# A change to a kernel

A Trainium2 kernel in Tile for eight cores. Each change is traced through the code before it is run; then its result is given, and at the end why.

## The inputs

From the reference program:

~~~python
D_MODEL = 1024
BATCH = 1
SEQ = 256
DEPTH = 1
DEC_BATCH = 1
DEC_SEQ = 512
PAST_LEN = 128
PLE_DIM = 256
N_ATTN_HEADS = 8
ATTN_HEAD_DIM = 64
ATTN_WIDTH = N_ATTN_HEADS * ATTN_HEAD_DIM
DILATED_PATTERNS = ((128, 1), (512, 4), (2048, 16))
REL_BUCKETS = 32
REL_MAX_DISTANCE = 1024
SSD_HEADS = 8
SSD_HEAD_DIM = 64
SSD_INNER = SSD_HEADS * SSD_HEAD_DIM
SSD_GROUPS = 2
SSD_STATE = 128
SSD_CONV = 5
SSD_CHUNK = 128
CONV_DIM = SSD_INNER + 2 * SSD_GROUPS * SSD_STATE
MIX_WIDTH = ATTN_WIDTH + SSD_INNER
IN_PROJ = 3 * ATTN_WIDTH + SSD_INNER + CONV_DIM + 2 * SSD_HEADS
PROJ_SPLITS = (ATTN_WIDTH, 2 * ATTN_WIDTH, 3 * ATTN_WIDTH, 3 * ATTN_WIDTH + SSD_INNER, 3 * ATTN_WIDTH + SSD_INNER + CONV_DIM)
N_EXPERTS = 16
EXPERT_FF = 2816
CAPACITY_FACTOR = 2
EPS = 1e-6
kernel_name = 'hybrid_dilated_ssd_expert_choice_encoder'
_drawn_inputs = setup_float32
def setup_float32(seed: int = 0) -> dict:
    key = jax.random.key(0)
    ks = jax.random.split(key, 24)
    f32 = jnp.float32
    nrm = lambda k, shape, scale: jax.random.normal(k, shape, f32) * scale
    gain = lambda k, shape: 1.0 + 0.05 * jax.random.normal(k, shape, f32)
    dt0 = jnp.exp(jax.random.uniform(ks[10], (DEPTH, 2, SSD_HEADS), f32, math.log(1e-3), math.log(1e-1)))
    return {
        'x_prompt': nrm(ks[0], (BATCH, SEQ, D_MODEL), 1.0),
        'x_sample': nrm(ks[1], (DEC_BATCH, DEC_SEQ, D_MODEL), 1.0),
        'p_prompt': nrm(ks[2], (DEPTH, BATCH, SEQ, PLE_DIM), 1.0),
        'p_sample': nrm(ks[3], (DEPTH, DEC_BATCH, DEC_SEQ, PLE_DIM), 1.0),
        'rel_bias': nrm(ks[4], (REL_BUCKETS, N_ATTN_HEADS), 0.2),
        'g_mix': gain(ks[5], (DEPTH, D_MODEL)),
        'w_in': nrm(ks[6], (DEPTH, D_MODEL, IN_PROJ), D_MODEL ** -0.5),
        'conv_w': nrm(ks[7], (DEPTH, SSD_CONV, CONV_DIM), SSD_CONV ** -0.5),
        'conv_b': nrm(ks[8], (DEPTH, CONV_DIM), 0.02),
        'dt_bias': dt0 + jnp.log(-jnp.expm1(-dt0)),
        'a_log': jnp.log(jax.random.uniform(ks[9], (DEPTH, 2, SSD_HEADS), f32, 1.0, 16.0)),
        'd_skip': gain(ks[11], (DEPTH, SSD_HEADS)),
        'g_ssd': gain(ks[12], (DEPTH, SSD_INNER)),
        'w_out': nrm(ks[13], (DEPTH, MIX_WIDTH, D_MODEL), MIX_WIDTH ** -0.5),
        'g_ffn': gain(ks[14], (DEPTH, D_MODEL)),
        'w_router': nrm(ks[15], (DEPTH, D_MODEL, N_EXPERTS), D_MODEL ** -0.5),
        'w_gate': nrm(ks[16], (DEPTH, N_EXPERTS, D_MODEL, EXPERT_FF), D_MODEL ** -0.5),
        'w_up': nrm(ks[17], (DEPTH, N_EXPERTS, D_MODEL, EXPERT_FF), D_MODEL ** -0.5),
        'w_down': nrm(ks[18], (DEPTH, N_EXPERTS, EXPERT_FF, D_MODEL), EXPERT_FF ** -0.5),
        'g_pg': gain(ks[19], (DEPTH, D_MODEL)),
        'w_pg': nrm(ks[20], (DEPTH, D_MODEL, D_MODEL), D_MODEL ** -0.5),
        'w_ple': nrm(ks[21], (DEPTH, PLE_DIM, D_MODEL), PLE_DIM ** -0.5),
        'g_ple': gain(ks[22], (DEPTH, D_MODEL)),
        'g_final': gain(ks[23], (D_MODEL,)),
    }
def setup_float32(seed=0):
    import zlib
    import numpy as np
    out = dict(_drawn_inputs(seed))
    spreads = {}
    factors = {'rel_bias': 3.078, 'd_skip': 2.88, 'g_pg': 7.25, 'g_ple': 2.845, 'conv_b': 3.048}
    for name, (base, spread) in spreads.items():
        noise = np.random.default_rng([zlib.crc32(name.encode()), seed]).standard_normal(out[name].shape)
        drawn = base * np.exp(spread * noise) if base else spread * noise
        out[name] = __import__('jax').numpy.asarray(drawn.astype(out[name].dtype))
    for name, factor in factors.items():
        out[name] = (out[name] * factor).astype(out[name].dtype)
    return out
def setup_inputs():
    return {k: jnp.asarray(v).astype(jnp.bfloat16) for k, v in setup_float32(0).items()}
~~~

## The kernel

This version passes the check below. Parts that the changes do not touch are left out, as marked.

~~~python
import math
import ml_dtypes
import numpy as np
import concourse.bass as bass
from concourse import mybir
BF = mybir.dt.bfloat16
F32 = mybir.dt.float32
ALU = mybir.AluOpType
ACT = mybir.ActivationFunctionType
AX = mybir.AxisListType
ALL = ("core_a", "core_b", "hbm")
GROUPS = [list(range(8))]
EPS = 1e-6
NEG = -30000.0
BASE = 16384
SLOT = 4096
# ... lines 17 to 33 left out
def _consts():
    p = np.arange(128)
    ident = np.eye(128)
# ... lines 37 to 46 left out
    cf = np.concatenate([ident, tri_incl, tri_strict, np.ones((128, 128)), mf, mb, iota, eps], 1)
# ... lines 48 to 55 left out
def kernel(tc, ins, outs):
    nc = tc.nc
    PE, V, S, G, SP = nc.tensor, nc.vector, nc.scalar, nc.gpsimd, nc.sync
    cbf_np, cf_np, oh_np = _consts()
    cbf_d = nc.inline_tensor(cbf_np, name="cbf_d")
    cf_d = nc.inline_tensor(cf_np, name="cf_d")
    oh_d = nc.inline_tensor(oh_np, name="oh_d")
    hank_d = nc.dram_tensor("hank_d", [1, 1024], BF)
    pid = SP.partition_id()
    grp = pid // 4
    w_in = ins["w_in"][0]
    wg_d, wu_d, wd_d = ins["w_gate"][0], ins["w_up"][0], ins["w_down"][0]
    with tc.sbuf_pool(name="arena", bufs=1) as ar, tc.psum_pool(name="ps", bufs=1) as pp, tc.manual_schedule():
        count = [0]
        def at(off, shape, dt, name):
            count[0] += 1
            assert off % 32 == 0
            return ar.tile(shape, dt, name=name, tag=f"{name}_{count[0]}", offset=off)
        class Region:
            def __init__(self, off, size):
                self.off, self.end = off, off + size
            def __call__(self, shape, dt, name):
                n = int(np.prod(shape[1:])) * (2 if dt == BF else 4)
                n = -(-n // 32) * 32
                o = self.off
                self.off += n
                assert self.off <= self.end, (name, self.off - self.end)
                return at(o, shape, dt, name)
# ... lines 84 to 92 stand in the diff
        ident, jx, ones, tie = cbf[:, 0:128], cbf[:, 128:256], cbf[:, 256:384], cbf[:, 384:896]
        blkc, nones = cbf[:, 896:900], cbf[:, 900:901]
# ... lines 95 to 107 stand in the diff
        last = []
        def wload(tile_ap, src):
            i = SP.dma_start(out=tile_ap, in_=src)
            if len(last) >= 4:
                tc.add_manual_dep(
                    i.ins, last[-4].ins.name,
                    mybir.DependencyInfo(mybir.DependencyClass.Sync, mybir.DependencyReason.DATA),
                    reason="short dma queue")
            last.append(i)
            return i
        order = []
# ... lines 119 to 132 stand in the diff
                    dh, f0 = c // 6, (c % 6) * 4
                    for j in range(2 if c % 6 < 5 else 1):
                        f = f0 + 2 * j
                        wload(t[:, 2 * j:2 * j + 2, :],
                              wd_d[e, f * 128:(f + 2) * 128, dh * 512:dh * 512 + 512].rearrange("(k p) d -> p k d", p=128))
                else:
                    src = wg_d if k == "g" else wu_d
                    t = at(o, [128, 8, 256], BF, "w" + k)
                    for h in range(2):
                        wload(t[:, h * 4:h * 4 + 4, :],
                              src[e, h * 512:(h + 1) * 512, c * 256:(c + 1) * 256].rearrange("(k p) f -> p k f", p=128))
                loaded[key] = t
        R0 = Region(slot(25), 12 * SLOT)
        xown = R0([96, 1024], BF, "xown")
        xT = at(slot(40), [128, 8, 8, 96], BF, "xT")
        RW = Region(slot(37), 3 * SLOT)
        wi = RW([128, 8, 578], BF, "wi")
        xn = RW([96, 1024], BF, "xn")
        wo = at(slot(43), [128, 8, 1024], BF, "wo")
        ohs = R0([33, 1024], BF, "ohs")
        hrow = R0([1, 1024], BF, "hrow")
        xTo = R0([128, 8, 96], BF, "xTo")
        rb = R0([33, 1], BF, "rb")
        cw = R0([6, 320], BF, "cw")
        hcol = R0([64, 8], BF, "hcol")
# ... lines 158 to 190 stand in the diff
        SP.dma_start(out=hcol[:], in_=ins["g_ssd"][0].rearrange("(r p) -> p r", p=64), allow_slow_non_contiguous=True)
        SP.dma_start(out=wrb[:], in_=ins["w_router"][0].rearrange("(k p) e -> p k e", p=128))
        for (p0, r0) in ((64, 0), (0, 512)):
            for h in range(2):
                wload(wo[p0:p0 + 64, h * 4:h * 4 + 4, :],
                      ins["w_out"][0][r0 + h * 256:r0 + h * 256 + 256, :].rearrange("(r p) d -> p r d", p=64))
        issue(17)
        S.preload_act_table_set("natural_log_exp_and_others")
        junk = R0([128, 1024], BF, "junk")
        hoff = R0.off
        hank = R0([128, 896], BF, "hank")
        with tc.collective(replica_groups=GROUPS, shared_outs=[xT[:]], sems=1, stream="x") as cc:
            S.activation(junk[0:96], xown[:], ACT.Square, accum_out=rst[0:96, 0:1])
            S.activation(rst[0:96, 1:2], rst[0:96, 0:1], ACT.Ln, bias=epsc[0:96], scale=1.0 / 1024)
            S.activation(rst[0:96, 1:2], rst[0:96, 1:2], ACT.Exp, scale=-0.5)
            V.tensor_scalar(xn[:], xown[:], rst[0:96, 1:2], None, ALU.mult)
            pt = ps("tp", BF)
            for k in range(8):
                PE.transpose(pt[:, k, 0:96], xn[:, k * 128:(k + 1) * 128], ident[0:96, 0:96])
            for h in range(2):
                s = slice(h * 4, h * 4 + 4)
                V.tensor_tensor(xTo[:, s, :], pt[:, s, 0:96], gcol[:, 0, s].unsqueeze(2).to_broadcast([128, 4, 96]), ALU.mult)
            for h in range(2):
                p_ = ps("pj")
                PE.matmul(p_[0:1, :], rb[:], ohs[:, h * 512:(h + 1) * 512], start=True, stop=True)
                S.copy(hrow[:, h * 512:(h + 1) * 512], p_[0:1, :])
            inc = cc.remote_dma_broadcast_einops(xT[:].rearrange("p r k f -> p r (k f)"), xTo[:].rearrange("p k f -> p (k f)"),
                                                 remote_sem=cc.sems[0], repeat="R p f -> S p R f")
            G.dma_start(out=hank_d[:, :], in_=hrow[:])
# ... lines 220 to 226 stand in the diff
        for m, (c0, n) in enumerate(((0, 128), (128, 128), (256, 64))):
            PE.transpose(ptw[0:n, m, 0:6], cw[:, c0:c0 + n], ident[0:6, 0:6])
        V.tensor_copy(cwT[:, 0:2, :], ptw[:, 0:2, 0:6])
        V.tensor_copy(cwT[0:64, 2, :], ptw[0:64, 2, 0:6])
        dg = R0([128, 3, 5, 128], BF, "dg")
        for m in range(3):
            n = 128 if m < 2 else 64
            for k in range(5):
                V.tensor_scalar(dg[0:n, m, k, 0:n], ident[0:n, 0:n], cwT[0:n, m, k:k + 1], None, ALU.mult)
        A = R0([128, 2], F32, "A")
        S.activation(A[:], scal[:, 2:4], ACT.Exp)
        seqs = ((0, 256, 0), (256, 512, 260))
        zoff = R0.off
        zr = R0([64, 768], BF, "zr")
        qoff = R0.off
        qT = R0([64, 768], BF, "qT")
        kT = R0([64, 768], BF, "kT")
        vt = R0([128, 6, 64], BF, "vt")
        dtc = R0([128, 2, 6], F32, "dtc")
        mixs = R0([128, 8, 96], BF, "mixs")
        mixa = R0([128, 8, 96], BF, "mixa")
        def xcols(si, k):
            return xT[:, :, k, 0:32] if si == 0 else xT[:, :, k, 32:96]
        def proj(c0, si):
            n = seqs[si][1]
            p_ = ps("pj")
            for k in range(8):
                PE.matmul(p_[:, 0:n], wi[:, k, c0:c0 + 128], xcols(si, k), start=k == 0, stop=k == 7)
# ... lines 255 to 257 left out
        for si in (1, 0):
            q0, n, b0 = seqs[si]
            p_ = ps("pj")
# ... lines 261 to 263 left out
        pv = ps("ac")
# ... lines 265 to 291 left out
        for si in (1, 0):
            q0, n, b0 = seqs[si]
            p_ = proj(384, si)
            V.tensor_scalar(qT[:, q0:q0 + n], p_[0:64, 0:n], 0.125, None, ALU.mult)
            S.copy(kT[:, q0:q0 + n], p_[64:128, 0:n])
        pc = ps("ac")
# ... lines 298 to 310 left out
        def attn_a(T):
            si = 0 if T < 2 else 1
            q0, n, b0 = seqs[si]
            t = T if si == 0 else T - 2
            p_ = ps("at")
            PE.matmul(p_[:, 0:n], qT[:, T * 128:(T + 1) * 128], kT[:, q0:q0 + n], start=True, stop=False)
            off = 384 - t * 128
            PE.matmul(p_[:, 0:n], jx, hank[:, off:off + n], start=False, stop=True)
            V.reduce_max(nm[:, T, 0:1], p_[:, 0:n], axis=AX.X, negate=True)
            E = E_[T % 2]
            S.activation(E[:, 0:n], p_[:, 0:n], ACT.Exp, bias=nm[:, T, 0:1], accum_out=nm[:, T, 1:2])
            V.reciprocal(nm[:, T, 1:2], nm[:, T, 1:2])
            V.tensor_scalar(E[:, 0:n], E[:, 0:n], nm[:, T, 1:2], None, ALU.mult)
        po = {}
        def attn_b(T):
            si = 0 if T < 2 else 1
            q0, n, b0 = seqs[si]
            nt, t0 = n // 128, q0 // 128
            t = T - t0
            if t == 0:
                po[si] = ps("ac")
            E, ET = E_[T % 2], ET_[T % 2]
            pe_ = ps("tp", BF)
            for j in range(nt):
                PE.transpose(pe_[:, j, :], E[:, j * 128:(j + 1) * 128], ident)
            (V.tensor_copy if T % 2 else S.copy)(ET[:, 0:nt, :], pe_[:, 0:nt, :])
            for j in range(nt):
                PE.matmul(po[si][64:128, t * 128:(t + 1) * 128], vt[:, t0 + j, :], ET[:, j, :], start=j == 0, stop=j == nt - 1)
            if t == nt - 1:
                o = mixs[64:128, :, 0:32] if si == 0 else mixs[64:128, :, 32:96]
                V.tensor_copy(o, po[si][64:128, 0:n].rearrange("p (c f) -> p c f", c=8))
        def rows(si):
            q0, n, b0 = seqs[si]
# ... lines 344 to 350 stand in the diff
            for t in range(nt):
                T = t0 + t
                blk = slice(t * 128, (t + 1) * 128)
                V.scalar_tensor_tensor(Df[:, 0, T, :], rw[0][:, blk], bia[:, 0, T:T + 1], mf, ALU.add, ALU.min)
                if t + 1 < nt:
                    S.activation(W[:, T, (t + 1) * 128:n], rw[0][:, (t + 1) * 128:n], ACT.Exp, bias=bia[:, 0, T:T + 1])
            for t in range(nt):
                T = t0 + t
                blk = slice(t * 128, (t + 1) * 128)
                V.scalar_tensor_tensor(Df[:, 1, T, :], rw[1][:, blk], bia[:, 1, T:T + 1], mb, ALU.subtract, ALU.max)
                if t > 0:
                    S.activation(W[:, T, 0:t * 128], rw[1][:, 0:t * 128], ACT.Exp, bias=bia[:, 1, T:T + 1], scale=-1.0)
        def proj_conv(m, si):
            q0, n, b0 = seqs[si]
            p_ = proj(m * 128, si)
            dst = xbp[:, m, b0 + 2:b0 + 2 + n]
            if m == 0:
                V.tensor_copy(dst, p_[:, 0:n])
            elif m == 1:
                S.copy(dst, p_[:, 0:n])
# ... lines 371 to 408 stand in the diff
        S.activation(zs[:], zr[:], ACT.Silu)
        for si in (1, 0):
            q0, n, b0 = seqs[si]
            for m, dst in ((0, BT), (1, CT), (2, xsT)):
                c = 128 if m < 2 else 64
                p_ = ps("pj")
                for k in range(5):
                    PE.matmul(p_[0:c, 0:n], dg[0:c, m, k, 0:c], xbp[0:c, m, b0 + k:b0 + k + n], start=k == 0, stop=k == 4)
                S.activation(dst[:, q0:q0 + n], p_[0:c, 0:n], ACT.Silu, bias=cwT[0:c, m, 5:6])
# ... lines 418 to 423 stand in the diff
        with tc.collective(replica_groups=GROUPS, shared_outs=[mixa[:]], sems=2, stream="mix") as cc:
            inc1 = cc.remote_dma_broadcast_einops(mixa[64:128], mixs[64:128], remote_sem=cc.sems[1], rearrange="R p S f -> S p R f")
            for si in (1, 0):
                q0, n, b0 = seqs[si]
                nt, t0 = n // 128, q0 // 128
                pcb = {}
                def cb(t):
                    pcb[t] = ps("at")
                    PE.matmul(pcb[t][:, 0:n], BT[:, (t0 + t) * 128:(t0 + t + 1) * 128], CT[:, q0:q0 + n], start=True, stop=True)
                cb(0)
                cb(1)
                px = ps("tp", BF)
                for t in range(nt):
                    PE.transpose(px[:, t, 0:64], xsT[:, (t0 + t) * 128:(t0 + t + 1) * 128], ident[0:64, 0:64])
                S.copy(xtok[:, t0:t0 + nt, :], px[:, 0:nt, 0:64])
                py = ps("ac")
                for t in range(nt):
# ... lines 441 to 452 stand in the diff
            cc.wait_inc(cc.sems[0], inc0, acquire=[mixa[0:64]])
        issue(3)
        RM = Region(RS, slot(37) - RS)
        hna = RM([128, 6, 1024], BF, "hna")
        affr = RM([128, 6, 2], F32, "affr")
        hn = RM([96, 1024], BF, "hn")
        sq = at(zoff, [64, 8, 96], BF, "sq")
        rbg = at(hoff, [64, 192], F32, "rbg")
        rnk = RM([128, 6, 2], F32, "rnk")
        rks = RM([128, 6, 2], F32, "rks")
        x1T = at(qoff, [128, 8, 96], F32, "x1T")
        RG = Region(slot(25) + 2048, RS - slot(25) - 2048)
        Gk = RG([128, 2, 1664], BF, "Gk")
# ... lines 466 to 471 stand in the diff
                for r in range(4):
                    PE.matmul(pg[0:64, g * 96:g * 96 + 96], ones[0:64, 0:64], sq[:, g * 4 + r, :], start=r == 0, stop=r == 3)
            S.activation(rbg[:], pg[0:64, 0:192], ACT.Ln, bias=epsc[0:64], scale=1.0 / 256)
            S.activation(rbg[:], rbg[:], ACT.Exp, scale=-0.5)
            for g in range(2):
# ... lines 477 to 499 stand in the diff
            V.reduce_max(rst[0:96, 6:7], pl[0:96, 0:16], axis=AX.X, negate=True)
            V.tensor_tensor(rst[0:96, 6:7], rst[0:96, 6:7], rs1, ALU.mult)
            S.activation(affo[:], pl[0:96, 0:16], ACT.Exp, bias=rst[0:96, 6:7], scale=rs1, accum_out=rst[0:96, 7:8])
            V.reciprocal(rst[0:96, 7:8], rst[0:96, 7:8])
            V.tensor_scalar(affo[:], affo[:], rst[0:96, 7:8], None, ALU.mult)
            V.tensor_scalar(hn[:, 0:512], x1[:, 0:512], rs1, None, ALU.mult)
            S.activation(hn[:, 512:1024], x1[:, 512:1024], ACT.Copy, scale=rs1)
            S.preload_act_table_set("silu_and_others")
            i0 = cc.remote_dma_broadcast_einops(affr[:], affo[:], remote_sem=cc.sems[0], rearrange="R (b a) (S e) -> S (R a) b e",
                                                sizes=dict(a=16, b=6, e=2))
# ... lines 510 to 515 stand in the diff
                for b in range(nb):
                    goff[b0 + b] = o
                    o += (nb - b) * 128
            for e in range(2):
                prs = {}
                for (b0, nb) in ((0, 2), (2, 4)):
                    prs[b0] = ps("at")
                    for b in range(nb):
                        PE.transpose(prs[b0][:, b * 128:(b + 1) * 128], affr[:, b0 + b, e:e + 1].to_broadcast([128, 128]), identf)
                for (b0, nb) in ((0, 2), (2, 4)):
                    for b in range(nb):
                        w = (nb - b) * 128
                        o = goff[b0 + b]
                        V.scalar_tensor_tensor(Gk[:, e, o:o + w], prs[b0][:, b * 128:nb * 128], affr[:, b0 + b, e:e + 1],
                                               tie[:, 0:w], ALU.subtract, ALU.is_gt, accum_out=rnk[:, b0 + b, e:e + 1])
                pcs = ps("ac")
                for (b0, nb) in ((0, 2), (2, 4)):
                    PE.matmul(pcs[:, b0:b0 + nb], ones, blkc[:, 0:nb], start=True, stop=False, skip_group_check=True)
                    for b1 in range(1, nb):
                        for b in range(b1):
                            o = goff[b0 + b] + (b1 - b) * 128
                            PE.matmul(pcs[:, b0 + b1:b0 + b1 + 1], Gk[:, e, o:o + 128], nones, start=False,
                                      stop=b1 == nb - 1 and b == b1 - 1, skip_group_check=True)
                V.tensor_tensor(rnk[:, :, e], rnk[:, :, e], pcs[:, 0:6], ALU.add)
# ... lines 540 to 543 left out
            cc.wait_inc(cc.sems[1], i1, acquire=[hna[:]])
            for (b0, nb, cap, off) in ((0, 2, 32, 0.0), (2, 4, 64, 32.0)):
                sl = slice(b0, b0 + nb)
                V.tensor_scalar(rks[:, sl, :], rnk[:, sl, :], float(cap), 1000.0, ALU.is_ge, ALU.mult)
                V.scalar_tensor_tensor(rks[:, sl, :], rnk[:, sl, :], off, rks[:, sl, :], ALU.add, ALU.add)
            for k2 in range(4):
                pd = ps("pj")
                pdv = pd[:, 0:384].rearrange("p (k e c) -> p k e c", k=2, e=2)
                for kk in range(2):
                    k = k2 * 2 + kk
                    for b in range(6):
                        lhs = hna[:, b, k * 128:(k + 1) * 128]
                        o, r = (pdv[:, kk, :, 0:32], ohP[:, b]) if b < 2 else (pdv[:, kk, :, 32:96], ohS[:, b - 2])
                        PE.matmul(o, lhs, r, start=b in (0, 2), stop=b in (1, 5))
                for kk in range(2):
                    k = k2 * 2 + kk
                    if kk:
                        V.tensor_scalar(xeT[:, k], pdv[:, kk], gff[:, k:k + 1], None, ALU.mult)
                    else:
                        S.activation(xeT[:, k], pdv[:, kk], ACT.Copy, scale=gff[:, k:k + 1])
# ... lines 564 to 569 stand in the diff
        sel = L([128, 2, 6, 96], BF, "sel")
        swt = L([96, 6, 8, 16], BF, "swt")
        sg_ = [L([128, 192], BF, "sg") for _ in range(3)]
        pin = L([96, 256], BF, "pin")
        pinT = L([128, 2, 96], BF, "pinT")
        gpb = L([96, 1024], BF, "gpb")
        gnb = L([96, 1024], BF, "gnb")
# ... lines 577 to 583 stand in the diff
        yea = [at(slot(16), [128, 6, 1024], BF, "yea0")]
        yea1 = [at(slot(19), [128, 6, 512], BF, "yea1a"), at(slot(21), [128, 6, 512], BF, "yea1b")]
        wple = at(slot(24), [128, 2, 1024], BF, "wple")
        wpg = at(slot(37), [128, 8, 1024], BF, "wpg")
        fin = at(slot(43), [96, 8, 1024], BF, "fin")
        def gate_up(e, c):
            wgt, wut = loaded["g", e, c], loaded["u", e, c]
            p_ = ps("pj")
            for u, w in ((0, wgt), (1, wut)):
                for f in range(2):
                    for k in range(8):
                        oo = (u * 2 + f) * 96
                        PE.matmul(p_[:, oo:oo + 96], w[:, k, f * 128:(f + 1) * 128], xeT[:, k, e, :], start=k == 0, stop=k == 7)
            sg = sg_[c % 3]
# ... lines 598 to 614 stand in the diff
                                affo[:, 2 * r + e:2 * r + e + 1], ALU.is_equal, ALU.mult)
            pt = ps("tp", BF)
# ... lines 617 to 628 stand in the diff
                PE.transpose(pt[:, k, 0:96], pin[:, k * 128:(k + 1) * 128], ident[0:96, 0:96])
            V.tensor_copy(pinT[:], pt[:, 0:2, 0:96])
            for h in range(2):
                p_ = ps("at")
                for k in range(2):
# ... lines 634 to 640 stand in the diff
            if c == 4:
# ... lines 642 to 701 stand in the diff
        SP.dma_start(out=outs[0][0].rearrange("(c t) d -> t c d", c=8), in_=fin[0:32])
        SP.dma_start(out=outs[1][0].rearrange("(c t) d -> t c d", c=8), in_=fin[32:96])
~~~

## The check

Each version is built for the chip and then run in the instruction-level simulator with its race detector on. The run must end, and the outputs must be finite and agree with the reference within bounds. A version can fail by a data race, a semaphore race, a deadlock, NaN or inf, wrong values, a read of memory that it has not written, or a refusal by the build. The simulator fills memory that was never written with NaN and refuses most reads of bytes that still belong to an earlier tile. Tile gives a tile its slot at its first write; tiles of one tag take their slots in the order in which the code first writes them, while other ready work may be reordered; a deadlock over slots is found when the kernel is built.

## Change 1, to the kernel above

~~~diff
--- before.py
+++ after.py
@@ -84,9 +84,8 @@
         def slot(i):
             return BASE + i * SLOT
         def ps(tag, dt=F32):
-            if dt == BF:
-                return pp.tile([128, 8, 128], BF, name=tag, tag=tag, bufs=2)
-            return pp.tile([128, 512], F32, name=tag, tag=tag, bufs=2)
+            shape = [128, 8, 128] if dt == BF else [128, 512]
+            return pp.tile(shape, dt, name=tag, tag=tag, bufs=1 if tag in ("ac", "tp") else 2)
         K = Region(0, BASE)
         cbf = K([128, 904], BF, "cbf")
         cf = K([128, 865], F32, "cf")
@@ -95,13 +94,15 @@
         identf, tri_i, tri_s, onesf = (cf[:, i * 128:(i + 1) * 128] for i in range(4))
         mf, mb = cf[:, 512:640], cf[:, 640:768]
         iota = cf[:, 768:864]
-        epsc = cf[:, 864:865]
+        epsc = K([128, 1], F32, "epsc")[:, 0:1]
         x1 = K([96, 1024], F32, "x1")
         affo = K([96, 16], F32, "affo")
         xeT = K([128, 8, 2, 96], BF, "xeT")
-        wr = K([128, 8, 16], F32, "wr")
+        x1Tg = K([128, 8, 96], F32, "x1Tg")
         gcol = K([128, 4, 8], BF, "gcol")
         gff = K([128, 8], F32, "gff")
+        gpf = K([128, 8], F32, "gpf")
+        scf = K([64, 1], F32, "scf")
         rst = K([128, 8], F32, "rst")
         rkr = K([96, 8, 2], F32, "rkr")
         half = K([128, 1], F32, "half")
@@ -119,14 +120,24 @@
         for e in range(2):
             for c in range(11):
                 order += [("g", e, c), ("u", e, c)]
+            if e:
+                order += [("p", 0, 0), ("q", 0, 0)]
             order += [("d", e, c) for c in range(12)]
         first = list(range(25)) + list(range(37, 47))
         cyc = list(range(16)) + [41, 42]
         loaded = {}
         def issue(n):
-            for key in order[len(loaded):len(loaded) + n]:
+            while n and order:
+                key = order.pop(0)
                 k, e, c = key
+                if k == "p":
+                    load_ple()
+                    continue
+                if k == "q":
+                    load_wpg(0)
+                    continue
                 i = len(loaded)
+                n -= 1
                 o = slot(first[i] if i < len(first) else cyc[(i - len(first)) % len(cyc)])
                 if k == "d":
                     t = at(o, [128, 4, 512], BF, "wd")
@@ -158,33 +169,36 @@
         hcf = R0([64, 8], F32, "hcf")
         scal = R0([128, 6], BF, "scal")
         wrb = R0([128, 8, 16], BF, "wrb")
+        wr = R0([128, 8, 16], F32, "wr")
         SP.dma_start(out=xown[0:32, :], in_=ins["x_prompt"][0][bass.ds(pid * 32, 32), :])
         SP.dma_start(out=xown[32:96, :], in_=ins["x_sample"][0][bass.ds(pid * 64, 64), :])
         SP.dma_start(out=cbf[:], in_=cbf_d[:, :])
+        V.memset(epsc, EPS)
+        for c0, off, n in ((0, grp * 128 + 512, 128), (128, grp * 128 + 768, 128), (256, pid * 64, 64)):
+            SP.dma_start(out=cw[0:5, c0:c0 + n], in_=ins["conv_w"][0][:, bass.ds(off, n)])
+            SP.dma_start(out=cw[5:6, c0:c0 + n], in_=ins["conv_b"][:, bass.ds(off, n)])
         G.dma_start(out=gcol[:, 0, :], in_=ins["g_mix"][0].rearrange("(k p) -> p k", p=128), allow_slow_non_contiguous=True)
         G.dma_start(out=ohs[:], in_=oh_d[:, :])
         V.memset(rb[:], 1.0)
         V.memset(half[:], -0.5)
         G.dma_start(out=rb[0:32, :], in_=ins["rel_bias"][:, :])
-        SP.dma_start(out=cf[:], in_=cf_d[:, :])
         def wiload(c0, src_off, n):
-            SP.dma_start(out=wi[:, :, c0:c0 + n], in_=w_in[:, bass.ds(src_off, n)].rearrange("(k p) c -> p k c", p=128),
-                         allow_slow_non_contiguous=True)
+            i = SP.dma_start(out=wi[:, :, c0:c0 + n], in_=w_in[:, bass.ds(src_off, n)].rearrange("(k p) c -> p k c", p=128),
+                             allow_slow_non_contiguous=True)
+            last.append(i)
         wiload(512, pid * 64 + 1024, 64)
         wiload(576, pid + 3072, 1)
         wiload(577, pid + 3080, 1)
         wiload(384, pid * 64, 64)
         wiload(448, pid * 64 + 512, 64)
+        SP.dma_start(out=cf[:], in_=cf_d[:, :])
+        SP.dma_start(out=scal[:, 0:2], in_=ins["dt_bias"][0].rearrange("d o -> o d").to_broadcast([128, 2]), allow_slow_non_contiguous=True)
+        SP.dma_start(out=scal[:, 2:4], in_=ins["a_log"][0].rearrange("d o -> o d").to_broadcast([128, 2]), allow_slow_non_contiguous=True)
+        SP.dma_start(out=scal[:, 4:5], in_=ins["d_skip"][:, :].to_broadcast([128, 1]), allow_slow_non_contiguous=True)
         wiload(0, grp * 128 + 2560, 128)
         wiload(128, grp * 128 + 2816, 128)
         wiload(256, pid * 64 + 2048, 64)
         wiload(320, pid * 64 + 1536, 64)
-        for c0, off, n in ((0, grp * 128 + 512, 128), (128, grp * 128 + 768, 128), (256, pid * 64, 64)):
-            SP.dma_start(out=cw[0:5, c0:c0 + n], in_=ins["conv_w"][0][:, bass.ds(off, n)])
-            SP.dma_start(out=cw[5:6, c0:c0 + n], in_=ins["conv_b"][:, bass.ds(off, n)])
-        SP.dma_start(out=scal[:, 0:2], in_=ins["dt_bias"][0].rearrange("d o -> o d").to_broadcast([128, 2]), allow_slow_non_contiguous=True)
-        SP.dma_start(out=scal[:, 2:4], in_=ins["a_log"][0].rearrange("d o -> o d").to_broadcast([128, 2]), allow_slow_non_contiguous=True)
-        SP.dma_start(out=scal[:, 4:5], in_=ins["d_skip"][:, :].to_broadcast([128, 1]), allow_slow_non_contiguous=True)
         issue(8)
         for i, n in ((1, "g_pg"), (2, "g_ffn")):
             SP.dma_start(out=gcol[:, i, :], in_=ins[n][0].rearrange("(k p) -> p k", p=128), allow_slow_non_contiguous=True)
@@ -220,7 +234,8 @@
             hap = hank_d[:, :]
             G.dma_start(out=hank[:], in_=bass.AP(tensor=hap.tensor, offset=hap.offset, ap=[[1, 128], [1, 896]]))
             xbp = R0([128, 3, 776], BF, "xbp")
-            G.memset(xbp[:], 0.0)
+            for c0, c1 in ((0, 2), (258, 262), (774, 776)):
+                V.memset(xbp[:, :, c0:c1], 0.0)
             cc.wait_inc(cc.sems[0], inc, acquire=[xT[:]])
         ptw = ps("tp", BF)
         cwT = R0([128, 3, 6], F32, "cwT")
@@ -344,7 +359,7 @@
             nt, t0 = n // 128, q0 // 128
             rw = []
             for d in range(2):
-                pr = ps("pj")
+                pr = ps("rw")
                 for t in range(nt):
                     PE.transpose(pr[:, t * 128:(t + 1) * 128], cum[:, d, t0 + t:t0 + t + 1].to_broadcast([128, 128]), identf)
                 rw.append(pr)
@@ -371,38 +386,42 @@
             else:
                 V.tensor_copy(dst[0:64], p_[0:64, 0:n])
                 S.copy(zr[:, q0:q0 + n], p_[64:128, 0:n])
+        proj_conv(0, 1)
         attn_a(2)
-        proj_conv(0, 1)
+        proj_conv(1, 1)
+        rows(1)
         attn_a(3)
+        proj_conv(2, 1)
         attn_b(2)
-        rows(1)
         attn_a(4)
+        proj_conv(0, 0)
         attn_b(3)
-        proj_conv(1, 1)
         attn_a(5)
+        proj_conv(1, 0)
         attn_b(4)
-        proj_conv(2, 1)
+        rows(0)
+        proj_conv(2, 0)
         attn_a(0)
         attn_b(5)
-        rows(0)
-        proj_conv(0, 0)
         attn_a(1)
         attn_b(0)
-        proj_conv(1, 0)
-        attn_b(1)
-        proj_conv(2, 0)
         S.activation(Wd[:, 0], Df[:, 0], ACT.Exp)
         S.activation(Wd[:, 1], Df[:, 1], ACT.Exp, scale=-1.0)
+        attn_b(1)
         for t in range(6):
             b = (t if t < 2 else t - 2) * 128
             V.tensor_tensor(W[:, t, b:b + 128], Wd[:, 0, t, :], Wd[:, 1, t, :], ALU.add)
         issue(3)
+        def warm(n):
+            p_ = ps("rw")
+            for i in range(n):
+                PE.matmul(p_[:, :], wo[:, i % 8, 0:128], wo[:, i % 8, 0:512], start=True, stop=True)
         RC = Region(slot(40), 3 * SLOT)
         BT = RC([128, 768], BF, "BT")
         CT = RC([128, 768], BF, "CT")
         xsT = RC([64, 768], BF, "xsT")
         xtok = RC([128, 6, 64], BF, "xtok")
-        ysb = RC([64, 512], F32, "ysb")
+        dsk = RC([64, 64], BF, "dsk")
         zs = RC([64, 768], BF, "zs")
         Gt_ = [RC([128, 512], BF, "Gt") for _ in range(2)]
         S.preload_act_table_set("silu_and_others")
@@ -418,6 +437,9 @@
         S.preload_act_table_set("natural_log_exp_and_others")
         V.tensor_copy(hcf[:], hcol[:])
         V.tensor_copy(gff[:], gcol[:, 2, :])
+        V.tensor_copy(gpf[:], gcol[:, 1, :])
+        V.tensor_copy(scf[:], scal[0:64, 4:5])
+        V.tensor_scalar(dsk[:], ident[0:64, 0:64], scf[:], None, ALU.mult)
         for r in range(8):
             V.tensor_scalar(wo[0:64, r, :], wo[0:64, r, :], hcf[:, r:r + 1], None, ALU.mult)
         V.tensor_tensor(wr[:], wrb[:], gcol[:, 2, :].unsqueeze(2).to_broadcast([128, 8, 16]), ALU.mult)
@@ -441,12 +463,12 @@
                     T = t0 + t
                     Gt = Gt_[t % 2]
                     V.tensor_tensor(Gt[:, 0:n], pcb[t][:, 0:n], W[:, T, 0:n], ALU.mult)
-                    PE.matmul(py[0:64, 0:n], xtok[:, T, :], Gt[:, 0:n], start=t == 0, stop=t == nt - 1)
+                    PE.matmul(py[0:64, 0:n], xtok[:, T, :], Gt[:, 0:n], start=t == 0, stop=False)
                     if t + 2 < nt:
                         cb(t + 2)
-                V.scalar_tensor_tensor(ysb[:, 0:n], xsT[:, q0:q0 + n], scal[0:64, 4:5], py[0:64, 0:n], ALU.mult, ALU.add)
+                PE.matmul(py[0:64, 0:n], dsk[:], xsT[:, q0:q0 + n], start=False, stop=True)
                 o = mixs[0:64, :, 0:32] if si == 0 else mixs[0:64, :, 32:96]
-                V.tensor_tensor(o, ysb[:, 0:n].rearrange("p (c f) -> p c f", c=8),
+                V.tensor_tensor(o, py[0:64, 0:n].rearrange("p (c f) -> p c f", c=8),
                                 zs[:, q0:q0 + n].rearrange("p (c f) -> p c f", c=8), ALU.mult)
             inc0 = cc.remote_dma_broadcast_einops(mixa[0:64], mixs[0:64], remote_sem=cc.sems[0], rearrange="R p S f -> S p R f")
             cc.wait_inc(cc.sems[1], inc1, acquire=[mixa[64:128]])
@@ -466,6 +488,7 @@
         ohP = RG([128, 2, 2, 32], BF, "ohP")
         ohS = RG([128, 4, 2, 64], BF, "ohS")
         with tc.collective(replica_groups=GROUPS, shared_outs=[hna[:], affr[:], rkr[:]], sems=3, stream="route") as cc:
+            warm(7)
             V.tensor_tensor(sq[:], mixa[0:64], mixa[0:64], ALU.mult)
             pg = ps("at")
             for g in range(2):
@@ -477,23 +500,25 @@
                 s = slice(g * 4, g * 4 + 4)
                 V.tensor_tensor(mixa[0:64, s, :], mixa[0:64, s, :],
                                 rbg[:, g * 96:g * 96 + 96].unsqueeze(1).to_broadcast([64, 4, 96]), ALU.mult)
+            warm(4)
             px1 = [ps("pj"), ps("pj")]
+            def x1t(h):
+                pt = ps("at")
+                for k in range(4):
+                    c = (h * 4 + k) * 128
+                    PE.transpose(pt[:, k * 96:k * 96 + 96], x1[:, c:c + 128], identf[0:96, 0:96])
+                (V.tensor_copy if h else S.copy)(x1T[:, h * 4:h * 4 + 4, :].rearrange("p k t -> p (k t)"), pt[:, 0:384])
             for h in range(2):
                 for r in range(8):
                     PE.matmul(px1[h][0:96, :], mixa[:, r, :], wo[:, r, h * 512:(h + 1) * 512], start=r == 0, stop=r == 7)
                 V.tensor_tensor(x1[:, h * 512:(h + 1) * 512], px1[h][0:96, :], xown[:, h * 512:(h + 1) * 512], ALU.add)
                 S.activation(junk[0:96, 0:512], x1[:, h * 512:(h + 1) * 512], ACT.Square, accum_out=rst[0:96, 2 + h:3 + h])
+                x1t(h)
             V.tensor_tensor(rst[0:96, 4:5], rst[0:96, 2:3], rst[0:96, 3:4], ALU.add)
             S.activation(rst[0:96, 5:6], rst[0:96, 4:5], ACT.Ln, bias=epsc[0:96], scale=1.0 / 1024)
             S.activation(rst[0:96, 5:6], rst[0:96, 5:6], ACT.Exp, scale=-0.5)
             issue(4)
             rs1 = rst[0:96, 5:6]
-            for h in range(2):
-                pt = ps("at")
-                for k in range(4):
-                    c = (h * 4 + k) * 128
-                    PE.transpose(pt[:, k * 96:k * 96 + 96], x1[:, c:c + 128], identf[0:96, 0:96])
-                (V.tensor_copy if h else S.copy)(x1T[:, h * 4:h * 4 + 4, :].rearrange("p k t -> p (k t)"), pt[:, 0:384])
             pl = ps("ac")
             for k in range(8):
                 PE.matmul(pl[0:96, 0:16], x1T[:, k, :], wr[:, k, :], start=k == 0, stop=k == 7)
@@ -510,6 +535,7 @@
             i1 = cc.remote_dma_broadcast_einops(hna[:], hn[:], remote_sem=cc.sems[1], repeat="R (b a) f -> S (R a) b f",
                                                 sizes=dict(a=16, b=6))
             cc.wait_inc(cc.sems[0], i0, acquire=[affr[:]])
+            V.tensor_tensor(x1Tg[:], x1T[:], gpf[:].unsqueeze(2).to_broadcast([128, 8, 96]), ALU.mult)
             goff = {}
             o = 0
             for b0, nb in ((0, 2), (2, 4)):
@@ -564,6 +590,18 @@
             i2 = cc.remote_dma_broadcast_einops(rkr[:], rks[:], remote_sem=cc.sems[2], rearrange="R (S a) b e -> S (b a) R e",
                                                 sizes=dict(a=16, b=6))
             cc.wait_inc(cc.sems[2], i2, acquire=[rkr[:]])
+        def load_ple():
+            SP.dma_start(out=pin[0:32, :], in_=ins["p_prompt"][0, 0])
+            SP.dma_start(out=pin[32:96, :], in_=ins["p_sample"][0, 0])
+            SP.dma_start(out=gpb[:], in_=ins["g_ple"][:, :].to_broadcast([96, 1024]))
+            SP.dma_start(out=gnb[:], in_=ins["g_final"][:].unsqueeze(0).to_broadcast([96, 1024]))
+            for h in range(2):
+                wload(wple[:, h, :], ins["w_ple"][0][h * 128:h * 128 + 128, :])
+        def load_wpg(h):
+            for j in range(2):
+                k = h * 4 + j * 2
+                i = wload(wpg[:, k:k + 2, :], ins["w_pg"][0][k * 128:k * 128 + 256, :].rearrange("(k p) d -> p k d", p=128))
+            return i
         L = Region(slot(25), 12 * SLOT)
         hT = [L([128, 22, 96], BF, "hT") for e in range(2)]
         ye = [L([96, 1024], BF, "ye") for e in range(2)]
@@ -577,7 +615,6 @@
         eh = L([96, 1024], F32, "eh")
         st = L([96, 8], F32, "st")
         jk = L([96, 1024], BF, "jk")
-        x2b = L([96, 1024], BF, "x2b")
         x2T = L([128, 8, 96], BF, "x2T")
         o = L([96, 1024], F32, "o")
         ob = L([96, 1024], BF, "ob")
@@ -598,17 +635,18 @@
             S.activation(sg[:], p_[:, 0:192], ACT.Silu)
             V.tensor_tensor(hT[e][:, 2 * c:2 * c + 2, :].rearrange("p f t -> p (f t)"), sg[:], p_[:, 192:384], ALU.mult)
             issue(2)
-        def down(e, dh):
-            p_ = ps("ac")
+        copies = []
+        def down(e, dh, between={}):
+            p_ = ps("rw")
             for c in range(6):
                 w = loaded["d", e, dh * 6 + c]
                 for j in range(4 if c < 5 else 2):
                     f = c * 4 + j
                     PE.matmul(p_[0:96, :], hT[e][:, f, :], w[:, j, :], start=f == 0, stop=f == 21)
                 issue(1)
-            q = dh * 512
-            S.copy(ye[e][:, q:q + 256], p_[0:96, 0:256])
-            V.tensor_copy(ye[e][:, q + 256:q + 512], p_[0:96, 256:512])
+                if c in between:
+                    between[c]()
+            copies.append(S.copy(ye[e][:, dh * 512:dh * 512 + 512], p_[0:96, :]))
         def selection(e):
             for r in range(8):
                 V.tensor_scalar(swt[:, :, r, :], iota[0:96, :].rearrange("p (b a) -> p b a", b=6), rkr[:, r, e:e + 1],
@@ -617,12 +655,11 @@
             for b in range(6):
                 PE.transpose(pt[:, b, 0:96], swt[:, b].rearrange("p r a -> p (r a)"), ident[0:96, 0:96])
             V.tensor_copy(sel[:, e], pt[:, 0:6, 0:96])
-        def rs_from(dst, a, b, mul=None):
-            V.tensor_tensor(dst, a, b, ALU.add)
-            V.tensor_scalar(dst, dst, 1.0 / 1024, EPS, ALU.mult, ALU.add)
+        def rs_from(dst, a, b, scale):
+            V.tensor_scalar(dst, a, b, scale, ALU.add, ALU.mult)
             G.tensor_tensor(dst, dst, half[0:96], ALU.pow)
-            if mul is not None:
-                V.tensor_scalar(dst, dst, mul, None, ALU.mult)
+        def add_eps(a):
+            V.tensor_scalar(a, a, 1024 * EPS, None, ALU.add)
         def ple():
             pt = ps("tp", BF)
             for k in range(2):
@@ -634,7 +671,8 @@
                     PE.matmul(p_[0:96, :], pinT[:, k, :], wple[:, k, h * 512:(h + 1) * 512], start=k == 0, stop=k == 1)
                 S.activation(jk[:, 0:512], p_[0:96, :], ACT.Square, accum_out=st[:, h:h + 1])
                 V.tensor_copy(eh[:, h * 512:(h + 1) * 512], p_[0:96, :])
-            rs_from(st[:, 2:3], st[:, 0:1], st[:, 1:2], 0.5)
+            add_eps(st[:, 0:1])
+            rs_from(st[:, 2:3], st[:, 0:1], st[:, 1:2], 1.0 / 256)
             V.scalar_tensor_tensor(eh[:], eh[:], st[:, 2:3], gpb[:], ALU.mult, ALU.mult)
         for c in range(11):
             gate_up(0, c)
@@ -642,60 +680,87 @@
                 selection(0)
             if c == 7:
                 selection(1)
-        SP.dma_start(out=pin[0:32, :], in_=ins["p_prompt"][0, 0])
-        SP.dma_start(out=pin[32:96, :], in_=ins["p_sample"][0, 0])
-        SP.dma_start(out=gpb[:], in_=ins["g_ple"][:, :].to_broadcast([96, 1024]))
-        SP.dma_start(out=gnb[:], in_=ins["g_final"][:].unsqueeze(0).to_broadcast([96, 1024]))
-        SP.dma_start(out=wple[:], in_=ins["w_ple"][0].rearrange("(k p) d -> p k d", p=128))
         with tc.collective(replica_groups=GROUPS, shared_outs=[yea[0][:], yea1[0][:], yea1[1][:]], sems=3, stream="ye") as cc:
             pat = dict(sizes=dict(a=16, b=6), repeat="R (b a) f -> S (R a) b f")
             down(0, 0)
             down(0, 1)
             j0 = cc.remote_dma_broadcast_einops(yea[0][:], ye[0][:], remote_sem=cc.sems[0], **pat)
+            cc.wait_inc(cc.sems[0], j0, acquire=[yea[0][:]])
             for c in range(11):
                 gate_up(1, c)
-                if c == 5:
+                if c == 8:
                     ple()
             down(1, 0)
             j1 = cc.remote_dma_broadcast_einops(yea1[0][:], ye[1][:, 0:512], remote_sem=cc.sems[1], **pat)
-            for h in range(2):
-                wload(wpg[:, h * 4:h * 4 + 4, :], ins["w_pg"][0][h * 512:h * 512 + 512, :].rearrange("(k p) d -> p k d", p=128))
-            down(1, 1)
+            cc.wait_inc(cc.sems[1], j1, acquire=[yea1[0][:]])
+            x2 = x1
+            pcm = [ps("ac"), ps("tp")]
+            cmt = [ps("at"), ps("at")]
+            pgt = [ps("pj"), ps("pj")]
+            def com(e, h, ct):
+                y = yea[0][:, :, h * 512:h * 512 + 512] if e == 0 else yea1[h][:]
+                if ct:
+                    for k in range(4):
+                        for b in range(6):
+                            PE.matmul(cmt[h][:, k * 96:k * 96 + 96], y[:, b, k * 128:k * 128 + 128], sel[:, e, b, :],
+                                      start=e == 0 and k == 0 and b == 0, stop=e == 1 and k == 3 and b == 5,
+                                      skip_group_check=True)
+                else:
+                    for b in range(6):
+                        PE.matmul(pcm[h][0:96, :], sel[:, e, b, :], y[:, b, :], start=e == 0 and b == 0, stop=e == 1 and b == 5,
+                                  skip_group_check=True)
+            def combine_a():
+                for h in range(2):
+                    com(0, h, True)
+                    com(0, h, False)
+            def combine_b(h):
+                com(1, h, True)
+                for k in range(4):
+                    V.scalar_tensor_tensor(x2T[:, h * 4 + k, :], cmt[h][:, k * 96:k * 96 + 96], gpf[:, h * 4 + k:h * 4 + k + 1],
+                                           x1Tg[:, h * 4 + k, :], ALU.mult, ALU.add)
+                com(1, h, False)
+                sl = slice(h * 512, (h + 1) * 512)
+                V.tensor_tensor(x2[:, sl], pcm[h][0:96, :], x1[:, sl], ALU.add)
+                S.activation(jk[:, sl], x2[:, sl], ACT.Square, accum_out=st[:, 3 + h:4 + h])
+                if h == 0:
+                    add_eps(st[:, 3:4])
+            def gate(h):
+                for h2 in range(2):
+                    for k in range(h * 4, h * 4 + 4):
+                        PE.matmul(pgt[h2][0:96, :], x2T[:, k, :], wpg[:, k, h2 * 512:h2 * 512 + 512], start=k == 0, stop=k == 7)
+            down(1, 1, {0: combine_a, 4: lambda: combine_b(0)})
             j2 = cc.remote_dma_broadcast_einops(yea1[1][:], ye[1][:, 512:1024], remote_sem=cc.sems[2], **pat)
-            cc.wait_inc(cc.sems[0], j0, acquire=[yea[0][:]])
-            cc.wait_inc(cc.sems[1], j1, acquire=[yea1[0][:]])
+            for j in range(2):
+                k = 4 + j * 2
+                i = SP.dma_start(out=wpg[:, k:k + 2, :], in_=ins["w_pg"][0][k * 128:k * 128 + 256, :].rearrange("(k p) d -> p k d", p=128))
+                tc.add_manual_dep(
+                    i.ins, copies[-1].ins.name,
+                    mybir.DependencyInfo(mybir.DependencyClass.Sync, mybir.DependencyReason.DATA),
+                    reason="behind the exchange")
             cc.wait_inc(cc.sems[2], j2, acquire=[yea1[1][:]])
-        x2 = x1
-        pcm = [ps("at"), ps("at")]
+            gate(0)
+        combine_b(1)
+        gate(1)
+        rs_from(st[:, 5:6], st[:, 3:4], st[:, 4:5], 1.0 / 256)
+        x2e = L([96, 1024], F32, "x2e")
         for h in range(2):
             sl = slice(h * 512, (h + 1) * 512)
-            for b in range(6):
-                PE.matmul(pcm[h][0:96, :], sel[:, 0, b, :], yea[0][:, b, sl], start=b == 0, stop=False)
-        pt = ps("tp", BF)
-        pgt = [ps("pj"), ps("pj")]
-        for h in range(2):
-            sl = slice(h * 512, (h + 1) * 512)
-            for b in range(6):
-                PE.matmul(pcm[h][0:96, :], sel[:, 1, b, :], yea1[h][:, b, :], start=False, stop=b == 5)
-            V.tensor_tensor(x2[:, sl], pcm[h][0:96, :], x1[:, sl], ALU.add)
-            V.tensor_copy(x2b[:, sl], x2[:, sl])
-            S.activation(jk[:, sl], x2[:, sl], ACT.Square, accum_out=st[:, 3 + h:4 + h])
-            s = slice(h * 4, h * 4 + 4)
-            for k in range(4):
-                PE.transpose(pt[:, h * 4 + k, 0:96], x2b[:, (h * 4 + k) * 128:(h * 4 + k + 1) * 128], ident[0:96, 0:96])
-            V.tensor_tensor(x2T[:, s, :], pt[:, s, 0:96], gcol[:, 1, s].unsqueeze(2).to_broadcast([128, 4, 96]), ALU.mult)
-            for h2 in range(2):
-                for k in range(h * 4, h * 4 + 4):
-                    PE.matmul(pgt[h2][0:96, :], x2T[:, k, :], wpg[:, k, h2 * 512:h2 * 512 + 512], start=k == 0, stop=k == 7)
-        rs_from(st[:, 5:6], st[:, 3:4], st[:, 4:5], 0.5)
+            V.tensor_tensor(x2e[:, sl], x2[:, sl], eh[:, sl], ALU.add)
         for h in range(2):
             sl = slice(h * 512, (h + 1) * 512)
             S.activation(o[:, sl], pgt[h][0:96, :], ACT.Tanh, scale=st[:, 5:6])
-            V.scalar_tensor_tensor(o[:, sl], o[:, sl], 1.0, eh[:, sl], ALU.add, ALU.mult)
-            V.tensor_tensor(o[:, sl], o[:, sl], x2[:, sl], ALU.add)
+        for h in range(2):
+            sl = slice(h * 512, (h + 1) * 512)
+            (G if h else V).tensor_tensor(o[:, sl], o[:, sl], eh[:, sl], ALU.mult)
+            V.tensor_tensor(o[:, sl], o[:, sl], x2e[:, sl], ALU.add)
             S.activation(jk[:, sl], o[:, sl], ACT.Square, accum_out=st[:, 6 + h:7 + h])
-        rs_from(st[:, 6:7], st[:, 6:7], st[:, 7:8])
-        V.scalar_tensor_tensor(ob[:], o[:], st[:, 6:7], gnb[:], ALU.mult, ALU.mult)
+        add_eps(st[:, 6:7])
+        for h in range(2):
+            sl = slice(h * 512, (h + 1) * 512)
+            V.tensor_tensor(x2e[:, sl], o[:, sl], gnb[:, sl], ALU.mult)
+        rs_from(st[:, 6:7], st[:, 6:7], st[:, 7:8], 1.0 / 1024)
+        V.tensor_scalar(ob[:, 0:640], x2e[:, 0:640], st[:, 6:7], None, ALU.mult)
+        S.activation(ob[:, 640:1024], x2e[:, 640:1024], ACT.Copy, scale=st[:, 6:7])
         with tc.collective(replica_groups=GROUPS, shared_outs=[fin[:]], sems=1, stream="fin") as cc:
             j = cc.remote_dma_broadcast_einops(fin[:], ob[:], remote_sem=cc.sems[0], repeat="R p f -> S p R f")
             cc.wait_inc(cc.sems[0], j, acquire=[fin[:]])
~~~

### Trace

1. Hunks in order.
   - `ps`: tags `ac` and `tp` drop to one buffer.
   - `K`: `epsc` is its own tile, `wr` leaves, `x1Tg`, `gpf`, `scf` arrive.
   - `issue`: pops `order`, which gains the keys `p` and `q`.
   - Start-up DMAs are reordered; `wr` moves into `R0`; `wiload` appends to `last`.
   - `xbp`: only pad columns are cleared, on V.
   - `rows` uses tag `rw`; the attention/conv sequence is reordered; `warm` and `dsk` arrive, `ysb` goes.
   - `py` takes the skip term by matmul.
   - Route: `warm`, `x1t` inside the loop, `x1Tg`.
   - `load_ple` and `load_wpg`; `x2b` goes; `down` uses `rw` and callbacks; norms are rearranged.
   - Tail: `com`, `combine_a`, `combine_b`, `gate`, split wpg load, `x2e`.

2. PSUM total. Tags are pj 2, at 2, rw 2, ac 1, tp 1, which makes 8 tiles. A BF tile is 8*128*2 = 2048 bytes and an F32 tile is 512*4 = 2048. The Trainium skill gives 8 banks of 2 KiB per partition, so the total fits exactly. `ps("tp")` in F32 has the same size.

3. Does one `ac` buffer deadlock? `po[1]` lives from `attn_b(2)` to the copy in `attn_b(5)`; `po[0]` first appears in `attn_b(0)`, later. `py` is one per `si`, then `pl`, then one `pcs` per `e`, each read before the next is written. For `tp`, each `pe_` is copied to `ET` before the next `attn_b`. For `rw`, `rows(1)` holds two and `rows(0)` comes after their readers on V and S. No cycle.

4. Attention order: a2 a3 b2 a4 b3 a5 b4 a0 b5 a1 b0 b1. `E_[0]` is written by a2, a4, a0 and read by b2, b4, b0 in turn; `E_[1]` by a3, a5, a1, read by b3, b5, b1. Every overwrite follows its reader. `Wd` is computed after both `rows` calls, so `Df` is complete.

5. `K` in bytes: 1824 + 3488 + 32 + 4096 + 64 + 3072 + 3072 + 64 + 32 + 32 + 32 + 32 + 64 + 32 = 15936, under 16384. `epsc` is written by `V.memset(epsc, EPS)` before the first `Ln`.

6. `wr` in `R0`: xown, ohs, hrow 2048 each, xTo 1536, rb 32, cw 640, hcol, hcf, scal 32 each, wrb 256 put it at 8704 to 9216 past `slot(25)`. `RG` starts at 2048; `Gk` takes 6656 up to 8704, so `ohP` (8704 to 8960) and `ohS` lie over `wr`. Is `wr` still needed then? Its last reads are the `pl` matmuls; the one-hots depend on `rnk`, later in the program. The overlap is ordered by the tile's release. `R0` grows by 512; the allocations in the left-out lines prevent forming its total and that of `RM`.

7. `xbp` pads. For `si` 0, columns 0 to 259 are read and 2 to 257 written, leaving 0, 1, 258, 259. For `si` 1, 260 to 775 are read and 262 to 773 written, leaving 260, 261, 774, 775. The cleared ranges (0,2), (258,262), (774,776) cover these. Slice m = 2 is read only on partitions 0 to 63, which are written.

8. Skip term. `dsk` is ident times `scf`, from `scal` column 4. The matmul has K = 64, M = 64, N = n, with `start=False, stop=True` after the t-loop, so it adds d*x onto `py`. The following V op takes one PSUM input, which is legal. `dsk` is 128 bytes where `ysb` was 2048.

9. `warm`: `wo` is filled on both partition halves by the (64,0) and (0,512) loads. It is read before `issue(4)` reclaims slots 43 to 46. Output goes to a separate `rw` bank.

10. `issue` by hand: 8+17+3+3+4 = 35 loads before `gate_up`. After `gate_up(0,9)` there are 55; in `gate_up(0,10)` load 55 is `u,1,10`, then `p` and `q` run, then `d,1,0`. `pin`, `wple`, `wpg` exist by then. With 11 more calls used, `down(0,*)` brings the count to 68.

11. Is `wple` at slot 24 loaded over data still wanted? Slot 24 holds `d,0,2`, read in `down(0,0)`, which follows in program order. The old code's `wple` DMA stood before `down(0,0)` too, at the same address, so the writer waits for that tile's readers. Could SP's wait close a cycle? Load 53 (slot 0) waits for `gate_up(1,0)`, load 55 for `gate_up(1,1)`. All weights for `down(0,*)` and those gate steps are earlier on SP: loads 22 to 33 and 34 to 37. `wpg` covers slots 37 to 40, loads 25 to 28, the last read in `down(0,1)`. Load 67 at slot 14 waits for load 49, `u,1,7`. Each wait points to work fed by earlier loads. `ple` at c == 8 needs `wple`, behind only `gate_up(1,1)`. No cycle.

12. The earlier `wait_inc` calls each follow their own broadcast; every core sends j0 after `down(0,1)`. `sems[0..2]` are distinct. The engine carrying the wait is not printed; nothing printed makes the send depend on a later consumer.

13. `cmt[h]`: `start` only at e = 0, k = 0, b = 0. The skill's PSUM page says this clears the whole bank on the written quadrants (M = 128, all four); writes without the flag then overwrite where clear and add where set. At k = 1, b = 0, columns 96 to 191 are clear and get overwritten; b = 1 adds; e = 1 adds. No second start occurs in that bank. `pcm` has one start over its 512 columns. `down(1,1)` accumulates in a `rw` bank, so callbacks between its matmuls do not disturb it.

14. Shapes: lhsT y [128,128] with sel [128,96] gives [128 features, 96 tokens]; `x2T = cmt*g + x1Tg`, and `x1Tg = x1T*g` was taken before `x2 = x1` is overwritten. `gate` sums k = 0..3, then 4..7, into `pgt`. The second half of `wpg` has a wait on `copies[-1]` and is read in `gate(1)`. At this point pj, at, ac and tp have no other live tile.

15. Norms: (s0 + 1024*EPS + s1)/256 = 4*(mean+eps), whose power -0.5 is half the reciprocal root, as the old factor 0.5. The final one uses 1/1024. Output: tanh*eh + (x2 + eh) equals the old (tanh+1)*eh + x2. G's multiply on `o`, `eh` is SBUF only, hence legal.

16. `L` sums to 40480 with `x2e`, under 49152. `x2e` is overwritten by `o*gnb` only after its add, on the same tracked tile.

17. No fault is established. The riskiest new access is the `cmt` accumulation with one start per bank, closed by `start=e == 0 and k == 0 and b == 0`; the SP stall over slots is next, closed by the load order. The remaining doubt is the unseen `R0` and `RM` totals. The forecast is that it passes.

Verdict before the run: it passes the check (chance of passing: 79 in 100).

### Result

The version passed the check.

## Why change 1 passed

A near version deadlocked:

~~~text
concourse.bass_interp.DeadlockException: Deadlock detected!
Tile eh_985 (needed by I-1895, InstTensorCopy from kernel.py::671) is waiting for a slot of tag 'eh_124' of pool 'arena' (bufs=1); live tiles on the bytes of that tag's free slots: x1T_741.
If tiles on the same bytes must be live at the same time, give one of them other bytes, for example with offset= or a larger ring window.
Core 0, ins I-1900, InstTensorCopy from kernel.py::671 deadlocked waiting for instruction I-1895, InstTensorCopy from kernel.py::671 to start in instruction I-1900
[cut]
~~~

From that version to this one:

~~~diff
--- before.py
+++ after.py
@@ -99,5 +99,5 @@
         affo = K([96, 16], F32, "affo")
         xeT = K([128, 8, 2, 96], BF, "xeT")
-        wr = K([128, 8, 16], F32, "wr")
+        x1Tg = K([128, 8, 96], F32, "x1Tg")
         gcol = K([128, 4, 8], BF, "gcol")
         gff = K([128, 8], F32, "gff")
@@ -170,4 +170,5 @@
         scal = R0([128, 6], BF, "scal")
         wrb = R0([128, 8, 16], BF, "wrb")
+        wr = R0([128, 8, 16], F32, "wr")
         SP.dma_start(out=xown[0:32, :], in_=ins["x_prompt"][0][bass.ds(pid * 32, 32), :])
         SP.dma_start(out=xown[32:96, :], in_=ins["x_sample"][0][bass.ds(pid * 64, 64), :])
@@ -535,4 +536,5 @@
                                                 sizes=dict(a=16, b=6))
             cc.wait_inc(cc.sems[0], i0, acquire=[affr[:]])
+            V.tensor_tensor(x1Tg[:], x1T[:], gpf[:].unsqueeze(2).to_broadcast([128, 8, 96]), ALU.mult)
             goff = {}
             o = 0
@@ -689,6 +691,4 @@
                 if c == 8:
                     ple()
-            x1Tg = L([128, 8, 96], F32, "x1Tg")
-            V.tensor_tensor(x1Tg[:], x1T[:], gpf[:].unsqueeze(2).to_broadcast([128, 8, 96]), ALU.mult)
             down(1, 0)
             j1 = cc.remote_dma_broadcast_einops(yea1[0][:], ye[1][:, 0:512], remote_sem=cc.sems[1], **pat)
~~~

The change could most easily have broken at the lifetime of `x1T`. It is placed with `at(qoff, ...)` on bytes of `R0`, and `L` starts at the same `slot(25)`, so that its `eh` later takes bytes that overlap it. The message names that pair.

The rule comes from the message: a tile's first write waits until live tiles on its bytes are released. In the near version the last reader of `x1T`, `V.tensor_tensor(x1Tg[:], x1T[:], ...)`, stood after the `gate_up(1, c)` loop, while `ple()` inside that loop, at `c == 8`, first writes `eh` with a `V.tensor_copy`. So the Vector engine's copy I-1895 waited for a release that depended on a later instruction of the same engine under `tc.manual_schedule()`, and I-1900 waited behind I-1895.

In this version the multiply stands in the route collective, right after `cc.wait_inc(cc.sems[0], i0, acquire=[affr[:]])`. `x1T` is therefore done before `ple()`. Its product must now outlive the early regions, so `x1Tg` sits in `K`. `K` then holds 15936 of 16384 bytes; keeping the 512 bytes of `wr` there would give 16448, which explains the move of `wr` to `R0`.

On a chip. No chip run of this version is shown, and a pass in the simulator leaves that open.

The trace in hindsight. No step reached what decides the case: when `x1T` is last read relative to the first write of `eh`. Step 14 dates the `x1Tg` product only against the overwriting of `x1`, step 11 tests only the weight, `wple` and `wpg` slots, and step 16 sums `L` without asking which earlier tiles lie under it.

Step 12 is false in "The engine carrying the wait is not printed": no engine carries it. By default `wait_inc` executes nothing; later accesses to the acquired buffers wait.

Step 17 names the `cmt` accumulation the riskiest access, but the near failure lay in the arena.

The counts in steps 2, 5, 6, 10, 11 and 16 recount correctly. The pass settles the `R0` and `RM` totals that step 6 left open behind left-out lines.

To carry over. When a change adds a late read of a tile placed at a fixed offset, find which later tile takes those bytes, and check that the read precedes that tile's first write in the order of the engine that does both.
